# A change to a kernel

A Trainium2 kernel in Tile. Each change is traced through the code before it is run; then its result is given, and at the end why.

## The inputs

From the reference program:

~~~python
D_MODEL = 1024
BATCH = 1
SEQ = 256
DEPTH = 2
N_A_LAYERS = (DEPTH + 1) // 2
N_B_LAYERS = DEPTH - N_A_LAYERS
HEAD_DIM = 64
MEM_HEADS = 4
MEM_WIDTH = MEM_HEADS * HEAD_DIM
PRIMARY_WIDTH = D_MODEL - MEM_WIDTH
B_HEADS = PRIMARY_WIDTH // HEAD_DIM
CONV_CH = PRIMARY_WIDTH
CONV_WIDTH = 31
D_FF = 256 * ((8 * D_MODEL // 3 + 255) // 256)
MOBA_BLOCK = 256
MOBA_TOPK = 3
Q_CHUNK = 16
ROPE_THETA = 500000.0
ROPE_DIM = HEAD_DIM // 4
EPS = 1e-6
kernel_name = 'conformer_conv_moba_yoco_hybrid'
_drawn_inputs = setup_inputs
def setup_inputs(seed: int = 0) -> dict:
    key = jax.random.key(seed)
    it = iter(jax.random.split(key, 64))
    def w(shape, fan_in):
        return jax.random.normal(next(it), shape, jnp.float32) * fan_in ** -0.5
    def gain(shape):
        return 1.0 + 0.01 * jax.random.normal(next(it), shape, jnp.float32)
    def bias(shape):
        return 0.01 * jax.random.normal(next(it), shape, jnp.float32)
    x = jax.random.normal(next(it), (BATCH, SEQ, D_MODEL), jnp.float32)
    mem = jax.random.normal(next(it), (BATCH, 256, D_MODEL), jnp.float32)
    offsets = jax.random.randint(next(it), (BATCH, 1), 0, 8192, dtype=jnp.int32)
    positions = (offsets + jnp.arange(SEQ, dtype=jnp.int32)[None, :]).astype(jnp.int32)
    return {
        'x': x, 'mem': mem, 'positions': positions,
        'ffn1_norm_g': gain((DEPTH, D_MODEL)),
        'ffn1_w_gate': w((DEPTH, D_MODEL, D_FF), D_MODEL),
        'ffn1_w_up': w((DEPTH, D_MODEL, D_FF), D_MODEL),
        'ffn1_w_down': w((DEPTH, D_FF, D_MODEL), D_FF),
        'mix_norm_g': gain((DEPTH, D_MODEL)),
        'mem_norm_g': gain((DEPTH, D_MODEL)),
        'w_mem_kv': w((DEPTH, D_MODEL, 2 * MEM_WIDTH), D_MODEL),
        'mem_q_norm_g': gain((DEPTH, HEAD_DIM)),
        'mem_k_norm_g': gain((DEPTH, HEAD_DIM)),
        'w_o': w((DEPTH, PRIMARY_WIDTH + MEM_WIDTH, D_MODEL), PRIMARY_WIDTH + MEM_WIDTH),
        'ffn2_norm_g': gain((DEPTH, D_MODEL)),
        'ffn2_w_gate': w((DEPTH, D_MODEL, D_FF), D_MODEL),
        'ffn2_w_up': w((DEPTH, D_MODEL, D_FF), D_MODEL),
        'ffn2_w_down': w((DEPTH, D_FF, D_MODEL), D_FF),
        'a_w_in': w((N_A_LAYERS, D_MODEL, 2 * CONV_CH + MEM_WIDTH), D_MODEL),
        'a_dw_kernel': w((N_A_LAYERS, CONV_WIDTH, 1, CONV_CH), CONV_WIDTH),
        'a_dw_bias': bias((N_A_LAYERS, CONV_CH)),
        'a_ln_g': gain((N_A_LAYERS, CONV_CH)),
        'a_ln_b': bias((N_A_LAYERS, CONV_CH)),
        'kv_norm_g': gain((D_MODEL,)),
        'w_kv': w((D_MODEL, 2 * PRIMARY_WIDTH), D_MODEL),
        'k_norm_g': gain((HEAD_DIM,)),
        'b_w_in': w((N_B_LAYERS, D_MODEL, PRIMARY_WIDTH + MEM_WIDTH), D_MODEL),
        'b_q_norm_g': gain((N_B_LAYERS, HEAD_DIM)),
    }
def setup_inputs(seed=0):
    import zlib
    import numpy as np
    out = dict(_drawn_inputs(seed))
    spreads = {}
    factors = {'ffn1_norm_g': 8.0,
     'mix_norm_g': 8.0,
     'mem_norm_g': 8.0,
     'mem_q_norm_g': 8.0,
     'mem_k_norm_g': 8.0,
     'ffn2_norm_g': 8.0,
     'a_dw_bias': 35.936,
     'a_ln_g': 64.0,
     'a_ln_b': 64.0,
     'kv_norm_g': 34.272,
     'k_norm_g': 35.813,
     'b_q_norm_g': 38.359}
    for name, (base, spread) in spreads.items():
        noise = np.random.default_rng([zlib.crc32(name.encode()), seed]).standard_normal(out[name].shape)
        drawn = base * np.exp(spread * noise) if base else spread * noise
        out[name] = __import__('jax').numpy.asarray(drawn.astype(out[name].dtype))
    for name, factor in factors.items():
        out[name] = (out[name] * factor).astype(out[name].dtype)
    return out
~~~

## The kernel

This version passes the check below. Parts that the changes do not touch are left out, as marked.

~~~python
from contextlib import ExitStack
import numpy as np
import concourse.bass as bass
import concourse.tile as tile
from concourse import mybir
from concourse._compat import with_exitstack
F32 = mybir.dt.float32
F32R = mybir.dt.float32r
BF16 = mybir.dt.bfloat16
I32 = mybir.dt.int32
AF = mybir.ActivationFunctionType
ALU = mybir.AluOpType
AX = mybir.AxisListType
P = 128
DM = 1024
KD = DM // P
SEQ = 256
NT = SEQ // P
DFF = 2816
KF = DFF // P
HD = 64
MEM_HEADS = 4
MW = MEM_HEADS * HD
PW = DM - MW
BH = PW // HD
NPAIR = BH // 2
CC = PW // P
# ... lines 28 to 30 left out
HALF = ROT // 2
EPS = 1e-6
SCALE = HD ** -0.5
CH = 2048
HC = 1024
NB = 2 * MW
WARM = 10
MASKED = 1e30
GROUP = 512
REST = PW - GROUP
FREQS = P // 2
BLOCK = P - PAD
BLOCKS = (SEQ + BLOCK - 1) // BLOCK
WINDOWS = ((0, 0), (0, 1), (1, 1), (1, 2))
D_SPEC = 0
D_FWD = HC
D_INV = D_FWD + len(WINDOWS) * P
ND = D_INV + BLOCK
# ... lines 49 to 56 left out
a0.ex1 b1.T a1.mn1 m0.o b2.pw1 b1.ev a0.mn0 a0.rc1 m1.tr1 a1.mn0 a0.ex0 a0.nm1 m1.tr0 b2.sc1 m0.hi m1.ev1 a2.S
m1.ev0 a0.nm0 a1.ex1 b2.sc0 a0.tr1 a1.ex0 a2.mn1 a0.tr0 m1.o a1.rc1 b2.rope a2.ex1 a1.nm1 a3.S a2.mn0 m1.hi
a0.ev1 m0.lo a0.ev0 m1.lo b2.T a2.ex0 a2.rc1 a1.nm0 a2.nm1 a1.tr1 a0.o a3.mn1 b2.ev a2.nm0 a3.ex1 a1.tr0 a4.S
a3.mn0 a0.hi a3.rc1 a1.ev1 lo11 a3.nm1 a1.ev0 a2.tr1 a3.ex0 a2.tr0 a4.mn1 a1.o a3.nm0 a4.ex1 a5.S a4.mn0
a2.ev1 a4.rc1 a0.lo a2.ev0 a4.nm1 a3.tr0 a4.ex0 a5.mn1 a2.o a5.mn0 a1.hi a3.tr1 a4.nm0 a3.ev0 a3.ev1 a4.tr1
a1.lo a5.ex0 a4.tr0 a3.o a5.ex1 a5.nm0 x0.0 a4.ev0 a5.rc1 tab a5.nm1 a4.ev1 a2.hi a3.hi a2.lo a4.o hi12 a3.lo
x1.0 a4.hi lo12 a4.lo a5.tr0 hi13 a5.tr1 x2.0 a5.ev1 lo13 a5.ev0 a5.o hi14 x3.0 a5.hi lo14 a5.lo x0.10 hi15
lo15 x1.10 e0.x x0.11 e0.h e2.x e0.q e0.l e2.h e0.a e2.q e2.l x2.10 hi16 e1.x e1.h lo16 x1.11 e1.q e1.a e4.x
# ... lines 65 to 71 stand in the diff
    "0x1.0000000000000p+0", "0x1.8d27600000000p-3", "0x1.3411900000000p-5", "0x1.ddee9e0000000p-8",
    "0x1.72ba420000000p-10", "0x1.1f91f00000000p-12", "0x1.be21880000000p-15", "0x1.5a0f4e0000000p-17")]
TWO_PI = 6.283185307179586
PI_1 = 6.28125
PI_2 = 0.0019340515136718750
PI_3 = TWO_PI - PI_1 - PI_2
ROUND = 12582912.0
V_FFN1, V_MIX, V_MEM, V_FFN2, V_KV = 0, 16, 32, 48, 64
# ... lines 80 to 84 left out
G_MQ, G_MK, G_K, G_Q = 0, 1, 3, 4
# ... lines 86 to 89 left out
def tile_kernel(ctx: ExitStack, tc: tile.TileContext, w, xT, memT, pos, vec, hg, const, spec, out):
    nc = tc.nc
    cp = ctx.enter_context(tc.tile_pool(name="cp", bufs=1))
    wp = ctx.enter_context(tc.tile_pool(name="wp", bufs=3))
    yp = ctx.enter_context(tc.tile_pool(name="yp", bufs=2))
    tp = ctx.enter_context(tc.tile_pool(name="tp", bufs=2))
    ps = ctx.enter_context(tc.tile_pool(name="ps", bufs=2, space=bass.MemoryType.PSUM))
# ... lines 97 to 114 left out
    for tiles, cols in ((slice(0, 1), slice(0, q)), (slice(1, 2), slice(q, HC)), (slice(2, 4), slice(HC, CH)),
                        (slice(4, KD), None)):
# ... lines 117 to 120 left out
    onel = cp.tile([P, 1], F32, name="onel")
    nc.vector.memset(onel, 1.0 / PW)
    onem = cp.tile([P, P], F32, name="onem")
    nc.vector.memset(onem, 1.0 / PW)
    mhalf = cp.tile([P, 16], F32, name="mhalf")
    nc.vector.memset(mhalf, -0.5)
    state = {"chunk": 0, "half": 0, "raw": None, "order": "", "last": {}, "between": None, "made": []}
    class Ordered:
        def __init__(self, engine, key):
            self.engine, self.key = engine, key
# ... lines 131 to 137 stand in the diff
        return in_order("A", i)
    def V(i):
        return in_order("V", i)
    def behind(i, other):
        tc.add_manual_dep(i.ins, other.ins.name,
                          mybir.DependencyInfo(mybir.DependencyClass.NoSync, mybir.DependencyReason.DATA),
                          reason="issue order")
    def in_order(engine, i):
        last = state["last"].get(engine)
        if engine in state["order"] and last is not None and last is not i:
            behind(i, last)
        state["last"][engine] = i
        return i
    def tables(func):
        behind(nc.scalar.activation(warm, onec, func), state["func"])
    def mmul(*a, **k):
        return in_order("P", nc.tensor.matmul(*a, **k))
    def transp(*a, **k):
        i = in_order("P", nc.tensor.transpose(*a, **k))
# ... lines 157 to 162 left out
        raw = wp.tile([P, CH], F32, name=f"raw{n}", tag="raw", bufs=3)
# ... lines 164 to 169 left out
    def half_hi():
        n, h = state["chunk"], state["half"]
        if h == 0:
            state["raw"] = load_chunk(n)
        raw = state["raw"][:, h * HC:(h + 1) * HC]
        wh = wp.tile([P, HC], F32R, name=f"wh{n}_{h}", tag="wh", bufs=4)
        wl = wp.tile([P, HC], F32R, name=f"wl{n}_{h}", tag="wl", bufs=4)
        state["chunk"], state["half"] = (n, 1) if h == 0 else (n + 1, 0)
        q = HC // 2 if n < 2 else HC
        parts = [slice(c, c + q) for c in range(0, HC, q)]
        def hi(s):
            state["act"] = act.activation(wh[:, s], raw[:, s], AF.Copy)
            return state["act"]
        def lo(s):
            state["dve"] = dve.tensor_tensor(wl[:, s], raw[:, s], wh[:, s].bitcast(F32), op=ALU.subtract)
            return state["dve"]
        return wh, wl, parts, hi, lo
    def make(n):
        for _ in range(n):
            wh, wl, parts, hi, lo = half_hi()
            for s in parts:
                hi(s)
                lo(s)
            state["made"].append((wh, wl))
# ... lines 194 to 197 left out
    def tiles_of(n_half):
        for n in range(n_half):
            wh, wl = half_chunk()
            for i in range(8):
                yield wh[:, i * P:(i + 1) * P], wl[:, i * P:(i + 1) * P]
    def mm3(o, wt, y, k, first, last, **kw):
        h, l = wt
        i = mmul(o, h, y[:, k, 0], start=first, stop=False, **kw)
        mmul(o, h, y[:, k, 1], start=False, stop=False, **kw)
        mmul(o, l, y[:, k, 0], start=False, stop=last, **kw)
        return i
    def mm2(o, wt, y, k, first, last, turn=None):
        h, l = wt
        a = mmul(o, h, y[:, k].rearrange("p a s -> p (a s)"), start=first, stop=False)
        if turn is not None:
            state["between"] = a
            turn()
            last_turn, state["between"] = state["between"], None
# ... lines 216 to 224 stand in the diff
    def both_halves(name, o, tag):
        c = tp.tile([P, SEQ], F32, name=name + "c", tag="cvq")
        act.activation(c, o[:, SEQ:], AF.Copy)
        a = tp.tile([P, SEQ], F32, name=name, tag=tag)
        dve.tensor_tensor(a, o[:, :SEQ], c, op=ALU.add)
        return a
    def mm3_tok(o, wh, wl, y, t, k, c, first, last):
        s = slice(t * P, (t + 1) * P)
        mmul(o, y[:, k, 0, s], wh[:, c], start=first, stop=False)
        mmul(o, y[:, k, 0, s], wl[:, c], start=False, stop=False)
        mmul(o, y[:, k, 1, s], wh[:, c], start=False, stop=last)
    def psum(name, tag="mm", bufs=4):
        return ps.tile([P, 512], F32, name=name, tag=tag, bufs=bufs)
    def y_tiles(name):
        return yp.tile([P, KD, 2, SEQ], F32R, name=name, tag="y")
    def scaled_split(y, src, k, g, on_dve=False):
# ... lines 241 to 247 left out
    def square_sum(name, acc, src, first, adder=gps):
# ... lines 249 to 254 left out
    def mean_cols(name, acc):
        pr = psum(name + "p", "aux", 2)
        for i in range(NT):
            mmul(pr[:, i:i + 1], acc[:, i * P:(i + 1) * P], onec, start=True, stop=True)
        v = tp.tile([P, NT], F32, name=name + "v", tag="rv")
        dve.tensor_scalar(v, pr[:, :NT], EPS, None, op0=ALU.add)
        state["stat"] = state["last"]["P"]
        return v
    def rstd_cols(name, acc):
        v = mean_cols(name, acc)
        r = tp.tile([P, NT], F32, name=name, tag="rc", bufs=3)
        gps.tensor_tensor(r, v, mhalf[:, :NT], op=ALU.pow)
        return r
    def query_eps(name, v):
        e = cp.tile([P, NT], F32, name=name, tag="qe")
        dve.tensor_scalar(e, v, HD * EPS, None, op0=ALU.mult)
        return e
# ... lines 272 to 280 left out
        return tp.tile([P, SEQ], F32, name=name, tag="acc")
    def ffn(name, y, acc, nexts, store=False, quick=False, hook=None, after=None, hook_down=None, r=None, plan=None):
        plan = plan or {}
        rows_at = [j for (j, _, _), what in plan.items() if what == "rows"]
        hs = cp.tile([P, KF, 2, SEQ], F32R, name=name + "hs", tag="hs")
        first = acc is None
# ... lines 287 to 305 left out
        for j in range(KF):
# ... lines 307 to 331 left out
            else:
                at = ("sc", 2) if first and j == 2 else ()
                pg, pu = psum(f"{name}g{j}", *at), psum(f"{name}u{j}", *at)
# ... lines 335 to 358 left out
        if after:
            tables(after)
        ys = [y_tiles(f"{name}y{i}") for i in range(len(nexts))]
        acc = new_acc(name + "acc")
        it = tiles_of(KD * KF // 8)
        for m in range(KD):
            po = psum(f"{name}o{m}")
            if hook_down:
                with tc.issue_after(state["act"].ins):
# ... lines 368 to 375 stand in the diff
                d = both_halves(f"{name}d{m}", po, "g")
                dve.scalar_tensor_tensor(d, d, 0.5, rb, op0=ALU.mult, op1=ALU.mult)
            else:
                d = tp.tile([P, SEQ], F32, name=f"{name}d{m}", tag="g")
                dve.scalar_tensor_tensor(d, po[:, :SEQ], 0.5, rb, op0=ALU.mult, op1=ALU.mult)
            dve.tensor_tensor(x[:, m], d, x[:, m], op=ALU.add)
# ... lines 382 to 384 left out
            last = quick and m == KD - 1
# ... lines 386 to 392 left out
    def heads_norm(name, t, n):
        sq = tp.tile([P, MW], F32, name=name + "q", tag="sq")
        act.activation(sq[:, :n * HD], t, AF.Square)
        ms = tp.tile([P, 4], F32, name=name + "m", tag="ms")
        dve.tensor_reduce(ms[:, :n], sq[:, :n * HD].rearrange("p (h d) -> p h d", d=HD), axis=AX.X, op=ALU.add)
        return ms
# ... lines 399 to 409 left out
    def gain_b(g, n):
        return gt[:, None, g * HD:(g + 1) * HD].to_broadcast([P, n, HD])
    def to_heads_T(name, src, dst, pair0, t, tag="aux", scale=1.0):
        pp = psum(name, tag, 2)
        for i in range(2):
            transp(pp[:, i * P:(i + 1) * P], src[:, i * P:(i + 1) * P], ident)
        act.activation(dst[:, pair0:pair0 + 2, t * P:(t + 1) * P],
                             pp[:, :2 * P].rearrange("p (a b) -> p a b", a=2), AF.Copy, scale=scale)
    def proj(name, y, *uses):
        os_ = [psum(f"{name}{t}") for t in range(NT)]
        n = MW * len(uses)
        per = HC // n
        for k0 in range(0, KD, per):
            wh, wl = half_chunk()
            for t in range(NT):
                for i in range(per):
                    k = k0 + i
                    mm3_tok(os_[t][:, :n], wh, wl, y, t, k, slice(i * n, (i + 1) * n), k == 0, k == KD - 1)
        for t in range(NT):
            for i, use in enumerate(uses):
                use(t, os_[t][:, i * MW:(i + 1) * MW])
# ... lines 431 to 438 stand in the diff
            rk = tp.tile([P, 4], F32, name=f"{name}r{t}", tag="hr")
            gps.tensor_tensor(rk, v, mhalf[:, :4], op=ALU.pow)
            t3 = tt.rearrange("p (h d) -> p h d", d=HD)
            dve.tensor_tensor(t3, t3, rk[:, :, None].to_broadcast([P, 4, HD]), op=ALU.mult)
            gps.tensor_tensor(t3, t3, gain_b(g, 4), op=ALU.mult)
            if rot:
                rope(f"{name}o{t}", t3[:, None], cosT[:, t:t + 1], sinT[:, t:t + 1])
            def turn():
                to_heads_T(f"{name}p{t}", tt, dst, pair0, t, scale=scale)
            if defer is None:
# ... lines 449 to 477 stand in the diff
        for t, (lo, hi) in enumerate(spans):
            for e in range(2):
                i = mmul(S[e][:, lo:hi], qT[hs[e], pair, t * P:(t + 1) * P], kT[hs[e], pair, :hi - lo],
                         start=t == 0 or not causal, stop=not causal, skip_group_check=causal)
                if t:
                    behind(i, opened[e])
                opened.append(i)
        if causal:
# ... lines 486 to 493 left out
                    in_order("V", dve.tensor_reduce(nb[e][:, t:t + 1], S[e][:, lo:hi], axis=AX.X, op=ALU.min))
            else:
                in_order("V", dve.tensor_reduce(nb[e], S[e].rearrange("p (t k) -> p t k", t=NT), axis=AX.X,
                                                      op=ALU.min))
        yield
        sm = [tp.tile([P, NT], F32, name=f"{name}u{e}", tag="sm", bufs=4) for e in range(2)]
        for e in range(2):
            for t, (lo, hi) in enumerate(spans):
                state["func"] = in_order("A", act.activation(
                    pr[e][:, lo:hi], S[e][:, lo:hi], AF.Exp, bias=nb[e][:, t:t + 1], scale=-1.0,
                    accum_out=sm[e][:, t:t + 1]))
        yield
        for e in range(2):
            rs = tp.tile([P, NT], F32, name=f"{name}rs{e}", tag="rs", bufs=4)
            in_order("V", dve.reciprocal(rs, sm[e]))
            for t, (lo, hi) in enumerate(spans):
# ... lines 510 to 516 stand in the diff
            blocks = ((0, 0), (P, 2 * P), (2 * P, P), (3 * P, 3 * P))
        for e in range(2):
            for src, dst in blocks:
                transp(pp[e][:, dst:dst + P], pr[e][:, src:src + P], ident)
        yield
        in_order("A", act.activation(pT[0][:, :width], pp[0][:, :width], AF.Copy))
        if causal:
            in_order("A", act.activation(pT[1][:, :width], pp[1][:, :width], AF.Copy))
        else:
            in_order("V", dve.tensor_copy(pT[1][:, :width], pp[1][:, :width]))
        yield
        o = psum(name + "o", *o_tag)
        vc = [slice(vcol0 + e * HD, vcol0 + (e + 1) * HD) for e in range(2)]
        for e in range(2):
            mmul(o[hs[e], :SEQ], v[:, 0, vc[e]], pT[e][:, :SEQ], start=True, stop=False)
        for e in range(2):
            if causal:
                mmul(o[hs[e], P:SEQ], v[:, 1, vc[e]], pT[e][:, SEQ:SEQ + P], start=False, stop=True)
            else:
                mmul(o[hs[e], :SEQ], v[:, 1, vc[e]], pT[e][:, SEQ:], start=False, stop=True)
# ... lines 537 to 547 stand in the diff
    def mem_prep(layer, y, ks):
        for k in ks:
            scaled_split(y, mT[:, k], k, V_MEM + layer * KD)
        return y
    def mem_kv(layer, y, rm):
        kT = cp.tile([P, 2, SEQ], F32, name=f"mk{layer}", tag="mk")
        v = cp.tile([P, NT, MW], F32, name=f"mv{layer}", tag="mv")
        proj(f"mkv{layer}", y, keys(f"mk{layer}", rm, G_MK + layer, kT, 0, False), values(f"mv{layer}", rm, v, 0))
        return kT, v
    def mem_kv_steps(name, mw, *uses):
        os_ = [psum(f"{name}{t}") for t in range(NT)]
        n = MW * len(uses)
        per = HC // n
        for k0 in range(0, KD, per):
            wh, wl = half_chunk()
# ... lines 563 to 570 left out
    def out_end(m, o, ys, acc, g, name):
        dve.tensor_tensor(x[:, m], o, x[:, m], op=ALU.add)
        scaled_split(ys, x[:, m], m, g)
        square_sum(f"{name}q{m}", acc, x[:, m], m == 0)
# ... lines 575 to 578 left out
    def prepare(j):
# ... lines 580 to 608 left out
                rr = tp.tile([P, NT, HALF], F32, name="rr", tag="rr")
# ... lines 610 to 625 left out
        if j == 5:
# ... lines 627 to 630 left out
            dft.append(cp.tile([P, ND], F32, name="dft", tag="kv"))
# ... lines 632 to 642 left out
    cosQ = cp.tile([P, NT, ROT], F32, name="cosQ")
    sinQ = cp.tile([P, NT, ROT], F32, name="sinQ")
    rm = cp.tile([P, NT], F32, name="rm")
    dft = []
    cb = cp.tile([P, CC], F32, name="cb")
    fwd = cp.tile([P, 2, len(WINDOWS) * P], F32R, name="fwd")
    my1 = []
    def memory1(m):
# ... lines 651 to 657 stand in the diff
    def place(*shape):
        n = int(np.prod(shape))
        taken[0] += n
        piece = taken[1][:, taken[0] - n:taken[0]]
        if len(shape) == 1:
            return piece
        names = [f"d{i}" for i in range(len(shape))]
        return piece.rearrange(f"p ({' '.join(names)}) -> p {' '.join(names)}", **dict(zip(names, shape)))
    taken.append(hc)
    spectra = place(2, PW)
    inv = place(BLOCK)
# ... lines 669 to 678 stand in the diff
        wc = wp.tile([P, HC], F32R, name="wc", tag="wh", bufs=4)
        rc = dft[0][:, D_SPEC:D_FWD]
        act.activation(wc[:TERMS], rc[:TERMS], AF.Copy)
        for rows, cols in ((slice(32, 64), slice(0, 2 * P)), (slice(64, TERMS), slice(2 * P, HC))):
            dve.tensor_tensor(wc[rows, cols], rc[rows, cols], wc[rows, cols].bitcast(F32), op=ALU.subtract)
        return wc
    act.activation(inv, dft[0][:, D_INV:ND], AF.Copy)
    def spectrum(wc):
        pa, pb, pc = psum("spa", "sc", 2), psum("spb", "sc", 2), psum("spc", "aux", 2)
        for i, o in enumerate((pa, pb)):
            mmul(o, wc[:TERMS, i * P:(i + 1) * P], wc[:TERMS, 2 * P:2 * P + GROUP], start=True, stop=True)
            mmul(pc[:, i * REST:(i + 1) * REST], wc[:TERMS, i * P:(i + 1) * P], wc[:TERMS, 2 * P + GROUP:], start=True,
                 stop=True)
# ... lines 692 to 723 stand in the diff
        for b in range(BLOCKS):
            mine = [(i, t) for i, (t, bb) in enumerate(WINDOWS) if bb == b]
            for j, (i, t) in enumerate(mine):
                s, f = slice(t * n, (t + 1) * n), slice(i * P, (i + 1) * P)
# ... lines 728 to 867 stand in the diff
    vuse = [values(f"sv{i}", rkv, vs, i * MW) for i in range(3)]
    proj("kv0", ykv, kuse[0], kuse[1])
    proj("kv1", ykv, kuse[2], vuse[0])
    proj("kv2", ykv, vuse[1], vuse[2])
    (y,), acc = ffn("c", y, acc, (V_MIX + KD,), after=AF.Exp, r=rkv,
                    plan={(2 + i, "g", 4): turn for i, turn in enumerate(turns)})
    qT = cp.tile([P, KD, SEQ], F32, name="q1T", tag="t8k")
    cat = y_tiles("cat1")
    ys = y_tiles("oby")
    room = cp.tile([P, KF * 2 * SEQ], F32, name="room", tag="hs")
    taken = [0]
    def place(*shape):
        n = int(np.prod(shape))
        taken[0] += n
        piece = room[:, taken[0] - n:taken[0]]
        if len(shape) == 1:
            return piece
        names = [f"d{i}" for i in range(len(shape))]
        return piece.rearrange(f"p ({' '.join(names)}) -> p {' '.join(names)}", **dict(zip(names, shape)))
    steps = {}
    def step(name):
        def add(f):
# ... lines 890 to 896 left out
        def _(i=i):
# ... lines 898 to 905 left out
        def _(i=i):
# ... lines 907 to 921 left out
        sq, ms, c = place(NT, 4, HD), place(NT, 4), place(NT, 4)
        at = {}
# ... lines 924 to 975 left out
    prs = [[place(2 * SEQ) for _ in range(2)] for _ in range(2)]
    pTs = [place(2 * SEQ) for _ in range(2)]
    def heads_pair(name, p, qT, kT, v, pair, causal, kc):
        hs = [slice(e * HD, (e + 1) * HD) for e in range(2)]
        vc = [slice(pair * P + e * HD, pair * P + (e + 1) * HD) for e in range(2)]
# ... lines 981 to 983 left out
        pr = prs[p % 2]
        at = {}
# ... lines 986 to 1064 left out
    sums = new_acc("obacc")
# ... lines 1066 to 1068 left out
        at = {}
        def product(h, i):
            wh, wl = halves[8 + 4 * h + mp][:2]
            for j, k in enumerate(OUT_KS[4 * h:4 * h + 4]):
                s = slice((i * 4 + j) * P, (i * 4 + j + 1) * P)
                opens = h == 0 and j == 0
                first = mm3(at["o"][:, i * SEQ:(i + 1) * SEQ], (wh[:, s], wl[:, s]), cat, k, opens and i == 0,
                            h == 1 and j == 3, skip_group_check=True)
                if opens and i == 0:
                    at["first"] = first
                elif opens:
                    behind(first, at["first"])
# ... lines 1081 to 1110 left out
    kT, v = kv1
# ... lines 1112 to 1123 left out
    y, acc = ys, sums
    ffn("d", y, acc, (), store=True, plan={(2, "g", 4): "rows"})
    assert state["chunk"] * CH * P == w.shape[0] * CH * P, state
def _pack_weights(np_, d):
    parts = []
# ... lines 1129 to 1133 left out
    def pair(m0, m1, n):
# ... lines 1135 to 1138 left out
    def cols(m, n=NB):
        chunks(blocks(m, n))
# ... lines 1141 to 1145 left out
    def ffn_kv(which, layer, memory):
        pair(d[f"{which}_w_gate"][layer], d[f"{which}_w_up"][layer], KF)
        if memory:
            up = parts.pop()
            cols(d["w_mem_kv"][layer])
            kv = parts.pop()
            parts.append(np_.concatenate([up[:MEM_AT], kv, up[MEM_AT:]], axis=0))
        chunks(a_tiles(d[f"{which}_w_down"][layer], KF, KD))
    ffn_kv("ffn1", 0, True)
# ... lines 1155 to 1164 stand in the diff
    cols(d["w_kv"])
    ffn_kv("ffn1", 1, False)
    b_in = d["b_w_in"][0]
    cols(np_.concatenate([b_in[:, PW:], b_in[:, :PW]], axis=1), MW)
    out_pairs(d["w_o"][1])
    ffn_kv("ffn2", 1, False)
    return np_.ascontiguousarray(np_.concatenate(parts, axis=0))
def _pack_vectors(np_, d):
    def c(v):
        return v.reshape(-1, P).T
    parts = []
# ... lines 1176 to 1179 left out
    parts.append(np_.tile(np_.stack([d["mem_q_norm_g"][1], d["b_q_norm_g"][0]], axis=1), (2, 1)))
    return np_.ascontiguousarray(np_.concatenate(parts, axis=1))
def _spectral(np_, d):
    f = np_.arange(FREQS)
    def rows(n):
# ... lines 1185 to 1197 left out
    whole = rows(np_.arange(P))
# ... lines 1199 to 1240 left out
~~~

## The check

Each version is built for the chip and then run in the instruction-level simulator with its race detector on. The run must end, and the outputs must be finite and agree with the reference within bounds. A version can fail by a data race, a semaphore race, a deadlock, NaN or inf, wrong values, a read of memory that it has not written, or a refusal by the build. The simulator fills memory that was never written with NaN and refuses most reads of bytes that still belong to an earlier tile. Tile gives a tile its slot at its first write; tiles of one tag take their slots in the order in which the code first writes them, while other ready work may be reordered; a deadlock over slots is found when the kernel is built.

## Change 1, to the kernel above

~~~diff
--- before.py
+++ after.py
@@ -65,7 +65,7 @@
 e1.l x2.11 e2.a e4.h e3.x e4.q e4.l hi17 x3.10 e5.x e3.q lo17 e3.h e3.a e5.h x3.11 e5.q e4.a e3.l hi18 e5.l
 e5.a e6.x lo18 e6.h hi19 e7.x e6.l e6.q e7.h lo19 e6.a e7.q e7.a e7.l
 """.split()
-CNR_AT = 4
+AHEAD = 3
 POOL_NORM = (1,)
 OUT_KS = (6, 7, 0, 1, 2, 3, 4, 5)
 INV_FREQ = [float.fromhex(h) for h in (
@@ -131,7 +131,8 @@
         def __getattr__(self, name):
             f = getattr(self.engine, name)
             def call(*a, **k):
-                return in_order(self.key, f(*a, **k))
+                i = f(*a, **k)
+                return in_order(self.key, i) if self.key in state["order"] else i
             return call
     dve, act, gps = Ordered(nc.vector, "V"), Ordered(nc.scalar, "A"), Ordered(nc.gpsimd, "G")
     def A(i):
@@ -216,9 +217,10 @@
         b = mmul(o[:, :SEQ], l, y[:, k, 0], start=False, stop=last)
         if turn is not None:
             behind(b, last_turn)
-    def mm_group(o, y):
-        for k, wt in enumerate(tiles_of(1)):
-            mm3(o[:, :SEQ], wt, y, k, k == 0, k == KD - 1)
+    def mm2_lo_first(o, wt, y, k, last):
+        h, l = wt
+        mmul(o[:, :SEQ], l, y[:, k, 0], start=False, stop=False)
+        mmul(o, h, y[:, k].rearrange("p a s -> p (a s)"), start=False, stop=last)
     def mm_group2(o, y, turns):
         for k, wt in enumerate(tiles_of(1)):
             mm2(o, wt, y, k, k == 0, k == KD - 1, turns.get(k))
@@ -368,8 +370,10 @@
                     hook_down(m)
             both_sums = m < KD - 1
             for k in range(KF):
-                if both_sums:
-                    mm2(po, next(it), hs, k, k == 0, k == KF - 1)
+                if both_sums and k % 2:
+                    mm2_lo_first(po, next(it), hs, k, k == KF - 1)
+                elif both_sums:
+                    mm2(po, next(it), hs, k, k == 0, False)
                 else:
                     mm3(po[:, :SEQ], next(it), hs, k, k == 0, k == KF - 1)
             if both_sums:
@@ -431,8 +435,12 @@
     def keys(name, r, g, dst, pair0, rot, defer=None, gq=None):
         scale = 1.0 if gq is None else vt[:, V_QG + gq:V_QG + gq + 1]
         def use(t, o):
+            normed(t, taken_out(t, o))
+        def taken_out(t, o):
             tt = tp.tile([P, MW], F32, name=f"{name}t{t}", tag="tok")
             act.activation(tt, o, AF.Copy, scale=r[:, t:t + 1])
+            return tt
+        def normed(t, tt):
             ms = heads_norm(f"{name}s{t}", tt, 4)
             v = tp.tile([P, 4], F32, name=f"{name}v{t}", tag="hv")
             dve.tensor_scalar(v, ms, 1.0 / HD, EPS, op0=ALU.mult, op1=ALU.add)
@@ -449,29 +457,15 @@
                 turn()
             else:
                 defer.append(turn)
+        use.taken_out, use.normed = taken_out, normed
         return use
     def values(name, r, dst, col0):
         def use(t, o):
             act.activation(dst[:, t, col0:col0 + MW], o, AF.Copy, scale=r[:, t:t + 1])
         return use
-    def queries(name, e, g, dst, pair0, defer):
-        def use(t, o):
-            ms = heads_norm(f"{name}s{t}", o, 4)
-            qg = tp.tile([P, MW], F32, name=f"{name}t{t}", tag="tok")
-            q3 = qg.rearrange("p (h d) -> p h d", d=HD)
-            dve.tensor_tensor(q3, o.rearrange("p (h d) -> p h d", d=HD), gain_b(g, 4), op=ALU.mult)
-            v = tp.tile([P, 4], F32, name=f"{name}v{t}", tag="hv")
-            dve.tensor_scalar(v, ms, e[:, t:t + 1], None, op0=ALU.add)
-            c = tp.tile([P, 4], F32, name=f"{name}c{t}", tag="hr")
-            gps.tensor_tensor(c, v, mhalf[:, :4], op=ALU.pow)
-            def turn():
-                dve.tensor_tensor(q3, q3, c[:, :, None].to_broadcast([P, 4, HD]), op=ALU.mult)
-                to_heads_T(f"{name}p{t}", qg, dst, pair0, t, "sc")
-            defer.append(turn)
-        return use
-    def attend_pair(name, qT, kT, v, vcol0, pair, causal, tag, done, pr, pT, o_tag=("mm", 4)):
+    def attend_pair(name, qT, kT, v, vcol0, pair, causal, tag, done, pr, pT, o_tag=("mm", 4), pp_tag="aux"):
         hs = [slice(e * HD, (e + 1) * HD) for e in range(2)]
-        S = [psum(f"{name}s{e}", *(("mm", 4) if tag == "mm" else ("sc", 2))) for e in range(2)]
+        S = [psum(f"{name}s{e}", tag, 2) for e in range(2)]
         spans = ((0, P), (P, 3 * P)) if causal else ((0, SEQ), (SEQ, 2 * SEQ))
         width = spans[1][1]
         opened = []
@@ -510,7 +504,7 @@
                 in_order("V", dve.tensor_scalar(pr[e][:, lo:hi], pr[e][:, lo:hi], rs[:, t:t + 1], None,
                                                       op0=ALU.mult))
         yield
-        pp = [psum(f"{name}pp{e}", "aux", 2) for e in range(2)]
+        pp = [psum(f"{name}pp{e}", pp_tag, 2) for e in range(2)]
         if causal:
             blocks = ((0, 0), (P, P), (2 * P, 2 * P))
         else:
@@ -537,11 +531,6 @@
         yield
         done(o[:, :SEQ])
         yield
-    def to_cat(cat, kc):
-        def done(o):
-            state["func"] = in_order("A", act.activation(cat[:, kc, 0], o, AF.Copy))
-            in_order("V", dve.tensor_tensor(cat[:, kc, 1], o, cat[:, kc, 0].bitcast(F32), op=ALU.subtract))
-        return done
     def go(head, n):
         for _ in range(n):
             next(head)
@@ -651,7 +640,7 @@
         if not my1:
             my1.append(y_tiles("my1"))
         mem_prep(1, my1[0], (m,))
-    (y,), acc = ffn("a", y, None, (V_MIX,), quick=True, hook=prepare, after=AF.Sigmoid, hook_down=memory1,
+    (y,), acc = ffn("a", y, None, (V_MIX,), quick=True, hook=prepare, after=AF.Exp, hook_down=memory1,
                     plan={(2, "u", 1): "mean", (3, "g", 3): "rows"})
     hc = cp.tile([P, KF * 2 * SEQ], F32, name="hc", tag="hs")
     taken = [0]
@@ -669,10 +658,12 @@
     tok = place(NT, PW)
     swap = place(BLOCKS, PW)
     prod = place(BLOCKS, PW)
-    cv = place(CC, SEQ)
-    pTs = place(2, 2 * SEQ)
+    late = place(CC * SEQ + 2 * SEQ)
+    cv = late[:, :CC * SEQ].rearrange("p (c s) -> p c s", c=CC)
+    prs = late.rearrange("p (i s) -> p i s", i=4)
+    pTs = prod.rearrange("p b c -> p (b c)")[:, :8 * SEQ].rearrange("p (i s) -> p i s", i=4)
+    rows = cp.tile([P, 2, 2, SEQ], F32R, name="rows")
     sqs = tok.rearrange("p t c -> p (t c)").rearrange("p (c s) -> p c s", c=CC)
-    prs = swap.rearrange("p b c -> p (b c)")[:, :8 * SEQ].rearrange("p (i s) -> p i s", i=4)
     sums = place(2, BLOCKS)
     bias = [cb[:, c:c + 1] for c in range(CC)]
     def taps():
@@ -692,32 +683,26 @@
         for i, o in enumerate((pa, pb)):
             act.activation(spectra[:, i, :GROUP], o, AF.Copy)
         act.activation(spectra[:, :, GROUP:], pc.rearrange("p (i c) -> p i c", i=2), AF.Copy)
-    def columns(name, mean_at=None):
-        os_ = [psum(f"{name}{t}") for t in range(NT)]
-        per = HC // GROUP
+    def columns(name, os_, n=GROUP, keep=0):
+        per = HC // n
         for k0 in range(0, KD, per):
             wh, wl = half_chunk()
-            if k0 == mean_at:
-                rr["v"] = mean_cols("cnr", acc)
             for t in range(NT):
                 for i in range(per):
-                    mm3_tok(os_[t], wh, wl, y, t, k0 + i, slice(i * GROUP, (i + 1) * GROUP), k0 + i == 0,
+                    mm3_tok(os_[t][:, :n], wh, wl, y, t, k0 + i, slice(i * n, (i + 1) * n), k0 + i == 0,
                             k0 + i == KD - 1)
-            yield os_
+                yield
     def gate(t, o, cols):
         state["func"] = act.activation(tok[:, t, cols], o, AF.Sigmoid, scale=rr["r"][:, t:t + 1])
     def glu(t, o, cols):
         dve.scalar_tensor_tensor(tok[:, t, cols], o, rr["r"][:, t:t + 1], tok[:, t, cols], op0=ALU.mult,
                                        op1=ALU.mult)
-    def parts(name, cols):
+    def parts(t, hl, cols):
+        hi, lo = hl
         n = cols.stop - cols.start
-        hi = wp.tile([P, HC], F32R, name=f"{name}h", tag="wh", bufs=4)
-        lo = wp.tile([P, HC], F32R, name=f"{name}l", tag="wl", bufs=4)
-        for t in range(NT):
-            s = slice(t * n, (t + 1) * n)
-            act.activation(hi[:, s], tok[:, t, cols], AF.Copy)
-            dve.tensor_tensor(lo[:, s], tok[:, t, cols], hi[:, s].bitcast(F32), op=ALU.subtract)
-        return hi, lo
+        s = slice(t * n, (t + 1) * n)
+        act.activation(hi[:, s], tok[:, t, cols], AF.Copy)
+        dve.tensor_tensor(lo[:, s], tok[:, t, cols], hi[:, s].bitcast(F32), op=ALU.subtract)
     def forward(hl, cols, outs):
         n = cols.stop - cols.start
         hi, lo = hl
@@ -728,140 +713,249 @@
                 mmul(outs[b], fwd[:, 0, f], hi[:, s], start=j == 0, stop=False)
                 mmul(outs[b], fwd[:, 0, f], lo[:, s], start=False, stop=False)
                 mmul(outs[b], fwd[:, 1, f], hi[:, s], start=False, stop=j == len(mine) - 1)
-            for q in range(2):
-                act.activation(swap[q * FREQS:(q + 1) * FREQS, b, cols],
-                                     outs[b][(1 - q) * FREQS:(2 - q) * FREQS], AF.Copy)
-            dve.tensor_tensor(prod[:, b, cols], outs[b], spectra[:, 0, cols], op=ALU.mult)
-            dve.tensor_tensor(swap[:, b, cols], swap[:, b, cols], spectra[:, 1, cols], op=ALU.mult)
-            dve.scalar_tensor_tensor(prod[:, b, cols], prod[:, b, cols], 1.0, swap[:, b, cols], op0=ALU.mult, op1=ALU.add,
-                                     accum_out=sums[:, int(cols.start > 0), b:b + 1])
+            yield
+    def product(cols, outs, b):
+        for q in range(2):
+            act.activation(swap[q * FREQS:(q + 1) * FREQS, b, cols],
+                           outs[b][(1 - q) * FREQS:(2 - q) * FREQS], AF.Copy)
+        dve.tensor_tensor(prod[:, b, cols], outs[b], spectra[:, 0, cols], op=ALU.mult)
+        dve.tensor_tensor(swap[:, b, cols], swap[:, b, cols], spectra[:, 1, cols], op=ALU.mult)
+        dve.scalar_tensor_tensor(prod[:, b, cols], prod[:, b, cols], 1.0, swap[:, b, cols], op0=ALU.mult, op1=ALU.add,
+                                 accum_out=sums[:, int(cols.start > 0), b:b + 1])
     def center():
         dve.tensor_tensor(sums[:, 0], sums[:, 0], sums[:, 1], op=ALU.add)
         dve.tensor_scalar(sums[:, 0], sums[:, 0], -1.0 / PW, None, op0=ALU.mult)
-        for b in range(BLOCKS):
-            dve.tensor_scalar(prod[:, b], prod[:, b], sums[:, 0, b:b + 1], None, op0=ALU.add)
+    def centered(b):
+        dve.tensor_scalar(prod[:, b], prod[:, b], sums[:, 0, b:b + 1], None, op0=ALU.add)
     def inverse(c, o):
         for b in range(BLOCKS):
             n = min(BLOCK, SEQ - b * BLOCK)
             mmul(o[:, b * BLOCK:b * BLOCK + n], prod[:, b, c * P:(c + 1) * P], inv[:, :n], start=True, stop=True)
-        act.activation(cv[:, c], o, AF.Identity, bias=bias[c])
-        act.activation(sqs[:, c], cv[:, c], AF.Square)
+        act.activation(sqs[:, c], o, AF.Square, bias=bias[c])
+        dve.tensor_scalar(cv[:, c], o, bias[c], None, op0=ALU.add)
     qT = cp.tile([P, 2, SEQ], F32, name="q0T", tag="q0T")
     kT, v = kv0
     rr = {}
     first, rest = slice(0, GROUP), slice(GROUP, PW)
-    cat = y_tiles("cat0")
-    turns = []
-    pairs = [attend_pair(f"am0{i}", qT, kT, v, i * P, i, False, "mm" if i else "sc", to_cat(cat, CC + i),
-                         [prs[:, 2 * i + e] for e in range(2)], [pTs[:, e] for e in range(2)], ("sc", 2))
+    heads_o = {}
+    def keep(i):
+        def done(o):
+            heads_o[i] = o
+        return done
+    def to_rows(i):
+        act.activation(rows[:, i, 0], heads_o[i], AF.Copy)
+        dve.tensor_tensor(rows[:, i, 1], heads_o[i], rows[:, i, 0].bitcast(F32), op=ALU.subtract)
+    pairs = [attend_pair(f"am0{i}", qT, kT, v, i * P, i, False, ("sc", "aux")[i], keep(i),
+                         [prs[:, 2 * i + e] for e in range(2)], [pTs[:, 2 * i + e] for e in range(2)], ("sc", 2),
+                         ("sc", "aux")[i])
              for i in range(2)]
+    mem_turns = []
+    def units(head, n):
+        for _ in range(n):
+            next(head, None)
+    def queries0(t):
+        o = mq[t][:, :MW]
+        ms = heads_norm(f"mq0s{t}", o, 4)
+        qg = tp.tile([P, MW], F32, name=f"mq0t{t}", tag="tok")
+        q3 = qg.rearrange("p (h d) -> p h d", d=HD)
+        dve.tensor_tensor(q3, o.rearrange("p (h d) -> p h d", d=HD), gain_b(G_MQ, 4), op=ALU.mult)
+        v_ = tp.tile([P, 4], F32, name=f"mq0v{t}", tag="hv")
+        dve.tensor_scalar(v_, ms, rr["e"][:, t:t + 1], None, op0=ALU.add)
+        c = tp.tile([P, 4], F32, name=f"mq0c{t}", tag="hr")
+        gps.tensor_tensor(c, v_, mhalf[:, :4], op=ALU.pow)
+        def scaled():
+            dve.tensor_tensor(q3, q3, c[:, :, None].to_broadcast([P, 4, HD]), op=ALU.mult)
+        def turn():
+            to_heads_T(f"mq0p{t}", qg, qT, 0, t, "sc")
+        return scaled, turn
+    state["order"] = "P"
+    make(2)
+    wc = taps()
+    make(1)
+    mq = [psum(f"mq0{t}") for t in range(NT)]
+    head = columns("mq0", mq, MW)
+    units(head, 2)
+    spectrum(wc)
+    units(head, 2)
+    make(1)
+    rr["v"] = mean_cols("cnr", acc)
+    rr["r"] = tp.tile([P, NT], F32, name="cnr", tag="rc", bufs=3)
+    gps.tensor_tensor(rr["r"], rr["v"], mhalf[:, :NT], op=ALU.pow)
+    rr["e"] = query_eps("cne", rr["v"])
+    state["order"] = "PVA"
+    q2 = [queries0(t) for t in range(NT)]
+    make(1)
+    for scaled, _ in q2:
+        scaled()
+    make(1)
+    pg = [psum(f"cg{t}") for t in range(NT)]
+    head = columns("cg", pg)
+    units(head, 4)
+    for _, turn in q2:
+        turn()
+    units(head, 2)
+    go(pairs[0], 1)
+    go(pairs[1], 1)
+    make(2)
+    go(pairs[0], 2)
+    go(pairs[1], 2)
+    units(head, 9)
+    go(pairs[0], 1)
+    make(1)
+    go(pairs[1], 1)
+    tables(AF.Sigmoid)
+    for t in range(NT):
+        gate(t, pg[t], first)
+    pa = [psum(f"ca{t}") for t in range(NT)]
+    head = columns("ca", pa)
+    units(head, 2)
+    go(pairs[0], 2)
+    units(head, 1)
+    go(pairs[1], 2)
+    make(1)
+    units(head, 2)
+    go(pairs[0], 1)
+    make(1)
+    units(head, 1)
+    go(pairs[1], 1)
+    make(1)
+    go(pairs[0], 1)
+    go(pairs[1], 1)
+    make(1)
+    to_rows(0)
+    to_rows(1)
+    units(head, 9)
+    split = cp.tile([P, NT * 2 * PW], F32R, name="split", tag="kv")
+    hf = split[:, :2 * GROUP], split[:, 2 * GROUP:4 * GROUP]
+    hr = split[:, 4 * GROUP:4 * GROUP + 2 * REST], split[:, 4 * GROUP + 2 * REST:4 * GROUP + 4 * REST]
+    for t in range(NT):
+        glu(t, pa[t], first)
+        parts(t, hf, first)
+    make(1)
+    pr = [psum(f"cr{t}") for t in range(NT)]
+    head = columns("cr", pr)
+    units(head, 2)
+    of = [psum("cx0", "sc", 2), psum("cx1", "sc", 2), psum("cx2", "aux", 2)]
+    units(forward(hf, first, of), BLOCKS)
+    product(first, of, 0)
+    product(first, of, 1)
+    make(1)
+    product(first, of, 2)
+    make(1)
+    units(head, 9)
+    for t in range(NT):
+        gate(t, pr[t][:, REST:], rest)
+        glu(t, pr[t][:, :REST], rest)
+        parts(t, hr, rest)
+    make(1)
+    tables(AF.Silu)
+    late_uses = []
+    def later(u):
+        def use(t, o):
+            late_uses.append((u, t, o))
+        return use
+    mem1 = mem_kv_steps("mkv1", my1[0], later(0), later(1))
+    go(mem1, 4)
+    os_ = [o[:, :REST] for o in (psum("cx3", "sc", 2), psum("cx4", "sc", 2), psum("cx5", "aux", 2))]
+    units(forward(hr, rest, os_), BLOCKS)
+    for b in range(BLOCKS):
+        product(rest, os_, b)
+    center()
+    for b in range(BLOCKS):
+        centered(b)
+    go(mem1, 8)
+    make(1)
+    po = [psum("cy0", "aux", 2), psum("cy1", "aux", 2), psum("cy2", "sc", 2), psum("cy3", "sc", 2), psum("cy4"), psum("cy5")]
+    pv = psum("lnv", "aux", 2)
+    def variance(c):
+        for i in range(NT):
+            mmul(pv[:, i:i + 1], sqs[:, c, i * P:(i + 1) * P], onel, start=c == 0 and i == 0, stop=c == CC - 1,
+                 skip_group_check=True)
+    for c in range(CC):
+        inverse(c, po[c][:, :SEQ])
+        if c == 1 or c == 3:
+            make(1)
+        if c > 2:
+            variance(c - 3)
+    go(mem1, 1)
+    for c in range(CC - 3, CC):
+        variance(c)
+    vc = tp.tile([P, NT], F32, name="lnvc", tag="rv")
+    dve.tensor_scalar(vc, pv[:, :NT], EPS, None, op0=ALU.add)
+    rl = tp.tile([P, NT], F32, name="lnr", tag="rc", bufs=3)
+    gps.tensor_tensor(rl, vc, mhalf[:, :NT], op=ALU.pow)
+    make(1)
+    go(mem1, 3)
     kvs = cp.tile([P, (2 * NPAIR + 4) * SEQ], F32, name="kvs", tag="kv")
     kTs = kvs[:, :NPAIR * SEQ].rearrange("p (a s) -> p a s", a=NPAIR)
     vs = kvs[:, NPAIR * SEQ:2 * NPAIR * SEQ].rearrange("p (t c) -> p t c", t=NT)
     kv1 = (kvs[:, 2 * NPAIR * SEQ:(2 * NPAIR + 2) * SEQ].rearrange("p (a s) -> p a s", a=2),
            kvs[:, (2 * NPAIR + 2) * SEQ:].rearrange("p (t c) -> p t c", t=NT))
-    mem_turns = []
-    mem1 = mem_kv_steps("mkv1", my1[0], keys("mk1", rm, G_MK + 1, kv1[0], 0, False, mem_turns, 0), values("mv1", rm, kv1[1], 0))
-    state["order"] = "P"
-    make(2)
-    wc = taps()
-    make(2)
-    for i, pg in enumerate(columns("cg", CNR_AT)):
-        if i == 1:
-            spectrum(wc)
-    rr["r"] = tp.tile([P, NT], F32, name="cnr", tag="rc", bufs=3)
-    gps.tensor_tensor(rr["r"], rr["v"], mhalf[:, :NT], op=ALU.pow)
-    rr["e"] = query_eps("cne", rr["v"])
-    state["order"] = "PVA"
-    make(3)
-    for t in range(NT):
-        gate(t, pg[t], first)
-    make(3)
-    for pa in columns("ca"):
-        pass
-    for t in range(NT):
-        glu(t, pa[t], first)
-    hl = parts("cf", first)
-    make(3)
-    ahead = columns("cr")
-    next(ahead)
-    next(ahead)
-    forward(hl, first, [psum("cx0", "sc", 2), psum("cx1", "sc", 2), psum("cx2", "aux", 2)])
-    make(1)
-    for pr in ahead:
-        pass
-    for t in range(NT):
-        gate(t, pr[t][:, REST:], rest)
-        glu(t, pr[t][:, :REST], rest)
-    hl = parts("cs", rest)
-    make(1)
-    tables(AF.Exp)
-    proj("mq0", y, queries("mq0", rr["e"], G_MQ, qT, 0, turns))
-    make(2)
-    forward(hl, rest, [o[:, :REST] for o in (psum("cx3", "sc", 2), psum("cx4", "sc", 2), psum("cx5", "aux", 2))])
-    go(mem1, 4)
-    for turn in turns:
-        turn()
-    go(pairs[0], 1)
-    go(pairs[1], 1)
-    center()
-    make(1)
-    go(mem1, 4)
-    go(pairs[0], 2)
-    po = [psum("cy0", "aux", 2), psum("cy1", "aux", 2), psum("cy2", "sc", 2)]
-    for c in range(CC):
-        inverse(c, po[c // 2][:, c % 2 * SEQ:(c % 2 + 1) * SEQ])
-    go(pairs[1], 2)
-    tables(AF.Silu)
-    for pair in pairs:
-        go(pair, 1)
-    go(mem1, 4)
-    pv = psum("lnv", "sc", 2)
-    for c in range(CC):
-        for i in range(NT):
-            mmul(pv[:, i:i + 1], sqs[:, c, i * P:(i + 1) * P], onel, start=c == 0 and i == 0, stop=c == CC - 1,
-                 skip_group_check=True)
-    vc = tp.tile([P, NT], F32, name="lnvc", tag="rv")
-    dve.tensor_scalar(vc, pv[:, :NT], EPS, None, op0=ALU.add)
-    rl = tp.tile([P, NT], F32, name="lnr", tag="rc", bufs=3)
-    gps.tensor_tensor(rl, vc, mhalf[:, :NT], op=ALU.pow)
-    go(pairs[0], 2)
-    go(mem1, 4)
+    key1 = keys("mk1", rm, G_MK + 1, kv1[0], 0, False, mem_turns, 0)
+    value1 = values("mv1", rm, kv1[1], 0)
+    found = []
+    for u, t, o in late_uses:
+        if u:
+            value1(t, o)
+        else:
+            found.append((t, key1.taken_out(t, o)))
+    opened = [psum(f"oao{m}") for m in range(AHEAD)]
+    outs = [list(tiles_of(1)) for _ in range(AHEAD)]
+    cat = y_tiles("cat0")
+    def out_part(i):
+        src = (rows, i - CC) if i >= CC else (cat, i)
+        for m in range(AHEAD):
+            mm2(opened[m], outs[m][i], *src, i == CC, i == CC - 1)
     rlb = psum("lnbp", "sc", 2)
     for i in range(NT):
         transp(rlb[:, i * P:(i + 1) * P], rl[:, i:i + 1].to_broadcast([P, P]), ident)
-    go(pairs[0], 1)
-    go(pairs[1], 2)
+    out_part(CC)
+    out_part(CC + 1)
     ln = {}
     def z_of(c):
         ln[c] = tp.tile([P, SEQ], F32, name=f"lz{c}", tag="g")
         dve.tensor_tensor(ln[c], cv[:, c], rlb[:, :SEQ], op=ALU.mult)
     z_of(0)
     z_of(1)
-    for pair in pairs:
-        go(pair, 1)
-    go(pairs[1], 1)
     for c in range(CC):
         p_ = tp.tile([P, SEQ], F32, name=f"lp{c}", tag="s")
         act.activation(p_, ln[c], AF.Silu, scale=vt[:, V_LG + c:V_LG + c + 1], bias=vt[:, V_LB + c:V_LB + c + 1])
         act.activation(cat[:, c, 0], p_, AF.Copy)
+        if c == 3:
+            wh, wl, whole, hi, lo = half_hi()
+            hi(whole[0])
         if c + 2 < CC:
             z_of(c + 2)
         dve.tensor_tensor(cat[:, c, 1], p_, cat[:, c, 0].bitcast(F32), op=ALU.subtract)
+        if c == 4:
+            lo(whole[0])
+            state["made"].append((wh, wl))
+    for t, tt in found:
+        key1.normed(t, tt)
+    for c in range(CC):
+        out_part(c)
     state["order"] = "P"
     ys = y_tiles("oay")
     acc = new_acc("oaacc")
-    it = tiles_of(KD)
-    for m in range(KD):
+    def out_m(m, po):
+        out_end(m, both_halves(f"oad{m}", po, "g") if m < KD - 1 else po[:, :SEQ], ys, acc, V_FFN2, "oa")
+    for m in range(AHEAD):
+        out_m(m, opened[m])
+    for m in range(AHEAD, KD):
         po = psum(f"oao{m}")
+        wt = list(tiles_of(1))
         for i in range(KD):
-            (mm2 if m < KD - 1 else mm3)(po if m < KD - 1 else po[:, :SEQ], next(it), cat, i, i == 0, i == KD - 1)
-        if m < NT:
-            mem_turns[m]()
-        out_end(m, both_halves(f"oad{m}", po, "g") if m < KD - 1 else po[:, :SEQ], ys, acc, V_FFN2, "oa")
+            src = (rows, i - CC) if i >= CC else (cat, i)
+            if m < KD - 1:
+                mm2(po, wt[i], *src, i == 0, i == KD - 1)
+            else:
+                mm3(po[:, :SEQ], wt[i], *src, i == 0, i == KD - 1)
+        if 0 <= m - AHEAD - 3 < NT:
+            mem_turns[m - AHEAD - 3]()
+        out_m(m, po)
     state["order"] = ""
     y = ys
-    (ykv, y), acc = ffn("b", y, acc, (V_KV, V_FFN1 + KD), plan={(2, "g", 5): "rows"})
+    (ykv, y), acc = ffn("b", y, acc, (V_KV, V_FFN1 + KD), plan={(2, "g", 4): "rows"})
     rkv = rstd_cols("rkv", acc)
     turns = []
     kuse = [keys(f"sk{i}", rkv, G_K, kTs, 2 * i, True, turns if i == 2 else None, 1) for i in range(3)]
@@ -1155,10 +1249,10 @@
     head = parts[0][:2].reshape(2, P, 2, KD, P).transpose(1, 3, 0, 2, 4).reshape(P, 2, CH)
     parts[0] = np_.concatenate([head.transpose(1, 0, 2), parts[0][2:]], axis=0)
     w_in = d["a_w_in"][0]
+    cols(w_in[:, 2 * PW:], MW)
     cols(w_in[:, PW:PW + GROUP])
     cols(w_in[:, :GROUP])
     cols(np_.concatenate([w_in[:, GROUP:PW], w_in[:, PW + GROUP:2 * PW]], axis=1))
-    cols(w_in[:, 2 * PW:], MW)
     cols(d["w_mem_kv"][1])
     out_w(d["w_o"][0])
     ffn_kv("ffn2", 0, False)
~~~

### Trace

1. Hunks in order.
 - `CNR_AT` goes, `AHEAD = 3` comes.
 - `Ordered.call` records and orders only if its key is in `state["order"]`.
 - `mm_group` is replaced by `mm2_lo_first`, used for odd `k` in the FFN down product.
 - `keys` splits into `taken_out` (tag "tok") and `normed`.
 - `queries` and `to_cat` go; `attend_pair` takes its S tag, plus `pp_tag`.
 - FFN "a" ends with the Exp table.
 - `prs` and `cv` share `late`; `pTs` lies over `prod`; new tile `rows`; `split` takes tag "kv".
 - `columns`, `parts`, `forward`, `product` and `center` are recut.
 - The main sequence is rewritten: "mm" 4, "sc" 2 and "aux" 2 banks, "wh"/"wl" 4 slots.
 - FFN "b" rows move to (2,"g",4); the weight packing puts the 256 query columns first.

2. `Ordered.call`. Does a stale `state["last"]` form a cycle? When "PVA" begins, `state["last"]` can hold at most an older A or V instruction, so an edge to it, if any, points backward. `mmul` and `transp` still call `in_order` directly, so `state["last"]["P"]` in `mean_cols` is fresh. Unprinted FFN lines that might read the A or V entry cannot be judged.

3. Down product. `k=0`: `mm2(..., True, False)` opens with a 512-column write, then adds to 256 columns. `k=1`: low first, no start, adding on set bits. `k=21` is odd (KF=22), so `mm2_lo_first(..., True)` closes on its 512-column matmul. Only the rounding order of the sums changes.

4. Weights. Query columns: `per = 1024//256 = 4`, so 2 halves; cg, ca and cr take 4 each, mkv 4, out 8. Packing order is query, gate, value, rest, mem, out; consumption is the same: h1-2, h3-6, h7-10, h11-14, h15-18, h19-26. Slices `i*n` match `cols(..., MW)`.

5. Tag "wh". Allocations are h1, h2, wc, h3, then h4 (after h1), h5 (wc), h6 (h2), and h_n after h_{n-4} from h7. Do the `make` calls outrun this under A/V order? h7 and h8 follow `units(head, 4)`, which reads h3 and h4. h12 follows `units(head, 2)`, which ends h8; h13 follows the unit ending h9. h14 follows h10, h15 follows h11. h16 is written before `units(head, 9)`, which reads h12: five are live in code order. The P queue then holds the first `forward` followed by cr on h12. Those matmuls need `hf`, earlier h tiles and the already assigned `pr` banks, nothing behind h16's copy on A or V. h12 is therefore consumed and h16 proceeds: a stall, no cycle.

6. Later ones: h17 needs h13, h18 h14, h19 h15, h20 h16 (read by `go(mem1, 8)`), h21 h17. `outs` pops h19-h21; h22, made at `c == 3`, needs h18, consumed by `go(mem1, 3)`. It is appended to `made` before m=3 pops it. h23 needs h19, freed once every `out_part` has run; those precede it on P.

7. Generator counts. `pairs[0]`: 1+2+1+2+1+1 = 8; `pairs[1]` likewise. The old sequence also made 8 each; seven yields are printed, one must lie in unprinted lines. `mem1`: 4+8+1+3 = 16, as before 4·4. The old code needed the uses to have run by then for `mem_turns[m]`, so `late_uses` has four entries. `forward` yields inside the `b` loop, so three `next` calls run all three blocks. `columns` yields 8 times at n=512; 4+2+9 and 2+1+2+1+9 exhaust it. At n=256 it yields 4, and 2+2 runs them all.

8. "sc" banks: spa, spb; q turns; S0 pair; pp0 pair; o0, o1; cx0, cx1; cx3, cx4; cy2, cy3; rlb. pp0 follows the exps that free S0; o0 and o1 follow the evacuations. cx0 needs `to_rows(0)`, written before it; cx3 and cx4 need `product(first, ...)`, also before. "aux": spc, cnrp, S1, pp1, cx2, cx5, cy0, cy1, pv, then the two `mem_turns`. `pv` first writes at `c == 3`; cy0 is freed by the Square and the V add of `inverse(0)`, both earlier. The chain closes.

9. "mm": mq, cg, ca (mq freed by `queries0`), cr (cg freed by `gate`), mkv (ca freed by `glu`), cy4/cy5 (cr freed by `gate` and `glu`). mkv banks stay until `value1` and `taken_out`, written before `opened` is used. oao0-2 need three, oao3 the fourth, oao4 the one freed by `out_m(0, ...)`.

10. Aliases. `late` has 1536+512 = 2048 elements; `prs` uses 4·512, `cv` 1536. `pTs` uses 2048 of `prod`'s 2304. `prod` is first written after both pairs' o matmuls, `cv` after their transposes; both are views of `hc`, whose accesses are tracked. `hc` total: 1536+98+1536+2304+2304+2048+6 = 9832 of 11264, taking BLOCK as 98 from an unprinted PAD. `sqs` over `tok` is written after `parts(..., rest)` read it.

11. Tag "kv": dft's last reads are `inv` and `taps`, before `split`; `split` is 3072 elements, ends at 2048+1024, and its last read is the rest `forward`, before `kvs` is written. `kvs` at 4096 elements is larger, so that slot does not grow. `rows` adds 4096 bytes; the total cannot be formed from the printed lines.

12. Tag "y": y, my1, cat0, oay with two slots. cat0 writes after cr has consumed y; oay after mem1. Tag "tok": the two `found` tiles live until m=6 and m=7 (`m - AHEAD - 3`), with no other "tok" tile between. "hr": two `c` tiles, both used in `scaled`.

13. Accumulation. `out_part` runs 6, 7, 0..5: start at `i == CC`, stop at `i == CC - 1`. Each opened bank is its own tile, so one start clears no neighbour. `rows[:, k]` is [P,2,SEQ], as `mm2` expects, and `to_rows` fills both parts first. `variance` starts once; the second column finds a cleared bit and overwrites, which the Trainium skill's PSUM page states for a matmul without `first_mm`. The inverse's starts clear bits only, never the finished columns.

14. New operands: Square with a [P,1] bias from PSUM on ScalarE computes (o+bias)², equal to the old square of `cv`; the V add has one PSUM input. Both read one bank, a collision risk the skill warns about even for two reads; their shared tile accesses are serialised by the bank tracking. `tables(AF.Sigmoid)` follows the last exp through `state["func"]`.

15. Weighing: no printed line yields a cycle, stale read or wrong sum. The riskiest access is h16's slot, with five halves live in code order, closed by cr's matmuls on h12 depending on nothing behind that copy. Residual doubt lies in the 4 KiB of `rows` and the unprinted helpers. The forecast is a pass.

Verdict before the run: it passes the check (chance of passing: 79 in 100).

### Result

The version passed the check. It also gave the right result on a Trainium2 chip.

## Why change 1 passed

A near version deadlocked:

~~~text
DeadlockException: Deadlock detected!
Tile oao2_2881 (needed by I-2887, InstMatmult from kernel.py::154) is waiting for a slot of tag 'mm' of pool 'ps' (bufs=4); all of that tag's slots are held by mkv10_2719, mkv11_2720, oao0_2879, oao1_2880.
Tile wh46_0_3062 (needed by I-3064, InstActivation from kernel.py::134) is waiting for a slot of tag 'wh' of pool 'wp' (bufs=4); all of that tag's slots are held by wh44_0_2815, wh44_1_2829, wh45_0_2867, wh45_1_3025.
Tile raw49_3257 (needed by I-3258, InstDMACopy from kernel.py::168) is waiting for a slot of tag 'raw' of pool 'wp' (bufs=3); all of that tag's slots are held by raw46_3060, raw47_3128, raw48_3198.
[cut]
~~~

From that version to this one (the hunks that bear on the fault; 13 others are left out):

~~~diff
--- before.py
+++ after.py
@@ -432,6 +436,10 @@
         scale = 1.0 if gq is None else vt[:, V_QG + gq:V_QG + gq + 1]
         def use(t, o):
+            normed(t, taken_out(t, o))
+        def taken_out(t, o):
             tt = tp.tile([P, MW], F32, name=f"{name}t{t}", tag="tok")
             act.activation(tt, o, AF.Copy, scale=r[:, t:t + 1])
+            return tt
+        def normed(t, tt):
             ms = heads_norm(f"{name}s{t}", tt, 4)
             v = tp.tile([P, 4], F32, name=f"{name}v{t}", tag="hv")
@@ -903,9 +886,18 @@
     gps.tensor_tensor(rl, vc, mhalf[:, :NT], op=ALU.pow)
     make(1)
-    go(mem1, 2)
-    uses = (keys("mk1", rm, G_MK + 1, kv1[0], 0, False, mem_turns, 0), values("mv1", rm, kv1[1], 0))
+    go(mem1, 3)
+    kvs = cp.tile([P, (2 * NPAIR + 4) * SEQ], F32, name="kvs", tag="kv")
+    kTs = kvs[:, :NPAIR * SEQ].rearrange("p (a s) -> p a s", a=NPAIR)
+    vs = kvs[:, NPAIR * SEQ:2 * NPAIR * SEQ].rearrange("p (t c) -> p t c", t=NT)
+    kv1 = (kvs[:, 2 * NPAIR * SEQ:(2 * NPAIR + 2) * SEQ].rearrange("p (a s) -> p a s", a=2),
+           kvs[:, (2 * NPAIR + 2) * SEQ:].rearrange("p (t c) -> p t c", t=NT))
+    key1 = keys("mk1", rm, G_MK + 1, kv1[0], 0, False, mem_turns, 0)
+    value1 = values("mv1", rm, kv1[1], 0)
+    found = []
     for u, t, o in late_uses:
         if u:
-            uses[u](t, o)
+            value1(t, o)
+        else:
+            found.append((t, key1.taken_out(t, o)))
     opened = [psum(f"oao{m}") for m in range(AHEAD)]
     outs = [list(tiles_of(1)) for _ in range(AHEAD)]
@@ -915,9 +907,9 @@
         for m in range(AHEAD):
             mm2(opened[m], outs[m][i], *src, i == CC, i == CC - 1)
-    out_part(CC)
-    out_part(CC + 1)
     rlb = psum("lnbp", "sc", 2)
     for i in range(NT):
         transp(rlb[:, i * P:(i + 1) * P], rl[:, i:i + 1].to_broadcast([P, P]), ident)
+    out_part(CC)
+    out_part(CC + 1)
     ln = {}
     def z_of(c):
@@ -930,10 +922,15 @@
         act.activation(p_, ln[c], AF.Silu, scale=vt[:, V_LG + c:V_LG + c + 1], bias=vt[:, V_LB + c:V_LB + c + 1])
         act.activation(cat[:, c, 0], p_, AF.Copy)
+        if c == 3:
+            wh, wl, whole, hi, lo = half_hi()
+            hi(whole[0])
         if c + 2 < CC:
             z_of(c + 2)
         dve.tensor_tensor(cat[:, c, 1], p_, cat[:, c, 0].bitcast(F32), op=ALU.subtract)
-    for u, t, o in late_uses:
-        if not u:
-            uses[u](t, o)
+        if c == 4:
+            lo(whole[0])
+            state["made"].append((wh, wl))
+    for t, tt in found:
+        key1.normed(t, tt)
     for c in range(CC):
         out_part(c)
~~~

The place most likely to break is the "mm" tag, with four banks. `mem_kv_steps` computes keys and values together (`n = MW * len(uses)` = 512), so mkv10 and mkv11 each hold both halves, and a bank is free only after both are read out. The three `opened` tiles then need a third bank beside them.

In the near version only the values were read before `out_part(CC)`; the keys waited for `if not u: uses[u](t, o)`, after the whole `cat` loop. The message fits: oao2 (I-2887) waits while mkv10, mkv11, oao0 and oao1 hold all four slots. Under order "PVA" the cycle closes. The `rlb` transposes stood behind that matmul on P, `z_of` needs `rlb`, the `AF.Silu` activations need `z_of`, and the key reads stood behind them on A. The wh46_0 and raw49 waits are likely downstream of it.

The passing version calls `key1.taken_out(t, o)` in the `late_uses` loop, before `opened` is first written, and keeps only the SBUF tile for `normed`. Moving `rlb` ahead of `out_part(CC)` also removes the P link; either change alone is not run.

The deciding rule, from the message and the code: a slot frees when all accessors of its tile, reads and writes, are done, and the accessors of the tile whose slot the waiter needs may not be ordered behind the waiter.

The trace in hindsight. The forecast was right. Step 9 decided it: "written before `opened` is used" names `value1` and `taken_out` as what frees the mkv banks, the exact fault of the near version. Step 15 ranked the h16 slot as riskiest instead, which the near run does not bear out. Step 7's eighth yield and step 10's 98 for BLOCK rested on left-out lines; step 11 could form no space total. The build settles that `rows` fits and that the generators driven by `go` do not run out, and the check and the chip run settle the values for that input.

To carry over. When accumulators are opened early under a forced engine order, count the tag's live PSUM banks at the first write and, where they fill the tag, check that every reader of the older bank whose slot must come free, both halves of a shared one, is issued ahead of anything that depends on the waiting matmul.
